# A change to a kernel

A Trainium2 kernel in raw Bass. Each change is traced through the code before it is run; then its result is given, and at the end why.

## The inputs

From the reference program:

~~~python
D_MODEL = 1024
BATCH = 1
SEQ = 1024
DEPTH = 2
PLE_DIM = 256
N_HEADS_DIFF = 4
DIFF_HEAD_DIM = 128
DIFF_HALF = DIFF_HEAD_DIM // 2
N_HEADS_FOX = 4
FOX_HEAD_DIM = 128
DIFF_W = N_HEADS_DIFF * DIFF_HEAD_DIM
FOX_W = N_HEADS_FOX * FOX_HEAD_DIM
MIX_W_EVEN = DIFF_W + FOX_W
EVEN_IN = 3 * DIFF_W + 3 * FOX_W + N_HEADS_FOX
Q_BLOCK = 128
GLA_HEADS = 4
GLA_DK = (D_MODEL // 2) // GLA_HEADS
GLA_DV = D_MODEL // GLA_HEADS
GLA_LOWRANK = 16
GLA_GATE_NORM = 16.0
GLA_CHUNK = 64
MIX_W_ODD = GLA_HEADS * GLA_DV
ODD_IN = 2 * GLA_HEADS * GLA_DK + 2 * GLA_HEADS * GLA_DV + GLA_LOWRANK
D_FF = 4 * D_MODEL
EPS = 1e-6
N_EVEN = (DEPTH + 1) // 2
N_ODD = DEPTH // 2
kernel_name = "hybrid_diff_fox_gla_trunk"
_drawn_inputs = setup_inputs
def setup_inputs(seed: int = 0) -> dict:
    key = jax.random.key(seed)
    ks = jax.random.split(key, 32)
    def nrm(k, shape, scale):
        return jax.random.normal(k, shape, jnp.float32) * scale
    def gain(k, shape):
        return 1.0 + 0.02 * jax.random.normal(k, shape, jnp.float32)
    return {
        "x": nrm(ks[0], (BATCH, SEQ, D_MODEL), 1.0),
        "p": nrm(ks[1], (DEPTH, BATCH, SEQ, PLE_DIM), 1.0),
        "norm_mix": gain(ks[2], (DEPTH, D_MODEL)),
        "norm_mlp": gain(ks[3], (DEPTH, D_MODEL)),
        "norm_ple": gain(ks[4], (DEPTH, D_MODEL)),
        "norm_final": gain(ks[5], (D_MODEL,)),
        "even_w_in": nrm(ks[6], (N_EVEN, D_MODEL, EVEN_IN), D_MODEL ** -0.5),
        "even_b_f": jax.random.uniform(ks[7], (N_EVEN, N_HEADS_FOX), jnp.float32, 1.0, 4.0),
        "lam_q1": nrm(ks[8], (N_EVEN, DIFF_HALF), 0.1),
        "lam_k1": nrm(ks[9], (N_EVEN, DIFF_HALF), 0.1),
        "lam_q2": nrm(ks[10], (N_EVEN, DIFF_HALF), 0.1),
        "lam_k2": nrm(ks[11], (N_EVEN, DIFF_HALF), 0.1),
        "diff_subln": gain(ks[12], (N_EVEN, DIFF_HEAD_DIM)),
        "even_w_o": nrm(ks[13], (N_EVEN, MIX_W_EVEN, D_MODEL), MIX_W_EVEN ** -0.5),
        "odd_w_in": nrm(ks[14], (N_ODD, D_MODEL, ODD_IN), D_MODEL ** -0.5),
        "odd_w_gk": nrm(ks[15], (N_ODD, GLA_LOWRANK, GLA_HEADS * GLA_DK), GLA_LOWRANK ** -0.5),
        "odd_b_gk": nrm(ks[16], (N_ODD, GLA_HEADS * GLA_DK), 0.1),
        "gla_onorm": gain(ks[17], (N_ODD, GLA_DV)),
        "odd_w_o": nrm(ks[18], (N_ODD, MIX_W_ODD, D_MODEL), MIX_W_ODD ** -0.5),
        "w_up": nrm(ks[19], (DEPTH, D_MODEL, D_FF), D_MODEL ** -0.5),
        "w_down": nrm(ks[20], (DEPTH, D_FF, D_MODEL), D_FF ** -0.5),
        "w_ple_gate": nrm(ks[21], (DEPTH, D_MODEL, D_MODEL), D_MODEL ** -0.5),
        "w_ple_proj": nrm(ks[22], (DEPTH, PLE_DIM, D_MODEL), PLE_DIM ** -0.5),
    }
def setup_inputs(seed=0):
    import zlib
    import numpy as np
    out = dict(_drawn_inputs(seed))
    spreads = {}
    factors = {'norm_ple': 49.634,
     'norm_final': 7.282,
     'lam_k1': 8.0,
     'lam_q2': 8.0,
     'diff_subln': 5.114,
     'odd_b_gk': 3.101,
     'gla_onorm': 30.901,
     'norm_mlp': 2.786}
    for name, (base, spread) in spreads.items():
        noise = np.random.default_rng([zlib.crc32(name.encode()), seed]).standard_normal(out[name].shape)
        drawn = base * np.exp(spread * noise) if base else spread * noise
        out[name] = __import__('jax').numpy.asarray(drawn.astype(out[name].dtype))
    for name, factor in factors.items():
        out[name] = (out[name] * factor).astype(out[name].dtype)
    return out
~~~

## The kernel

This version passes the check below. Parts that the changes do not touch are left out, as marked.

~~~python
from contextlib import ExitStack
import concourse.bass as bass
from concourse import mybir
from concourse.alu_op_type import AluOpType as ALU
F32 = mybir.dt.float32
F32R = mybir.dt.float32r
I32 = mybir.dt.int32
ACT = mybir.ActivationFunctionType
AX = mybir.AxisListType.X
ds = bass.ds
P = 128
D = 1024
SEQ = 1024
KT = D // P
HALF = SEQ // 2
NQT = SEQ // P
FF = 4 * D
CHUNKS = FF // HALF
UPS = HALF // P
FOLDED = CHUNKS - 1
PAIRS = KT // 2
BLOCKS = 7
# ... lines 23 to 63 left out
class Idx:
    def __init__(self, c, terms=()):
        self.c, self.terms = c, tuple(terms)
    def __add__(self, n):
        if isinstance(n, Idx):
            return Idx(self.c + n.c, self.terms + n.terms)
        return Idx(self.c + n, self.terms)
    def times(self, m):
        return Idx(self.c * m, [(k * m, r) for k, r in self.terms])
    def half(self):
        return Idx(self.c // 2, [(k // 2, r) for k, r in self.terms])
    @property
    def parity(self):
        assert all(k % 2 == 0 for k, _ in self.terms)
        return self.c % 2
    def at(self, add=0):
        v = self.c + add
        for k, r in self.terms:
            v = r * k + v
        return v
    def cols(self, n, scale=None, add=0):
        s = self.times(n if scale is None else scale)
        return ds(s.at(add), n)
# ... lines 87 to 115 left out
PLAN = [plan_layer(0), plan_layer(1)]
FOLD = [("A11", "B11", "A", True), ("S1", "T1", "D", True), ("A12", "B21", "A", False), ("S2", "T2", "B", True),
        ("S3", "T3", "E", True), ("S4", "B22", "D", False), ("A22", "T4", "E", True)]
W_BLOCK = [f[0] for f in FOLD]
X_BLOCK = [f[1] for f in FOLD]
A_RAW = {"A11": 0, "A12": 1, "A21": 2, "A22": 3}
S_RAW = {"S1": 0, "S2": 1, "S3": 2, "S4": 3}
# ... lines 123 to 125 left out
def folded_chunk(layer, c):
    return layer * FOLDED + c
def hid_base(layer, c):
    return layer * (2 * BLOCKS * FOLDED + 2 * UPS) + 2 * BLOCKS * c
def build_trunk(nc, x_t, p_t, panels, pairs, gains, b_f, lam_vec, g_sub, w_gk, b_gk, g_on, out_t):
    m_dram = nc.dram_tensor("level_masks", [P, 8 * P], F32, kind="Internal").ap()
    h_dram = nc.dram_tensor("h_spill", [KT, P, SEQ], F32, kind="Internal").ap()
    ctx = ExitStack()
    with ctx:
# ... lines 135 to 168 left out
        b_hi, b_lo, o_raw, pt_hi, pt_lo = m["b_hi"], m["b_lo"], m["o_raw"], m["pt_hi"], m["pt_lo"]
# ... lines 170 to 183 left out
        wraw = sb("wraw", [P, 2, KT, P])
# ... lines 185 to 192 left out
        zt, zs, cm, q1_rest = m["zt"], m["zs"], m["cm"], m["q1_rest"]
# ... lines 194 to 221 left out
        w_loaded = [sem("w_loaded0"), sem("w_loaded1")]
        w_hi_ready, w_lo_ready = sem("w_hi_ready"), sem("w_lo_ready")
        unit_ready, unit_free = sem("unit_ready"), sem("unit_free")
        x_hi_ready, x_lo_ready = sem("x_hi_ready"), sem("x_lo_ready")
        sq_ready, sq_added = sem("sq_ready"), sem("sq_added")
# ... lines 227 to 250 left out
        w_sums_ready, blk_hi_ready, blk_lo_ready = sem("w_sums_ready"), sem("blk_hi_ready"), sem("blk_lo_ready")
        fold_done, m1_ready, fold_read, fold_added = (sem("fold_done"), sem("m1_ready"), sem("fold_read"),
# ... lines 253 to 268 left out
            return hd.times(NQT) + (DIFF_HEADS * NQT + i)
        def second_halves(a, lv):
            hb = 64 >> lv
            return a.rearrange("p (b n) -> p b n", n=2 * hb)[:, :, hb:2 * hb]
        def state_c(c):
            return state[:, c % 2]
# ... lines 275 to 284 stand in the diff
        def _(sp):
            def load_panel(p):
                if not (isinstance(p.at(), int) and p.at() < 2):
                    sp.wait_ge(w_lo_ready, p.at(-1))
                sp.dma_start(wraw[:, p.parity].rearrange("p k m -> p (k m)"),
                             panels[p.cols(1)].rearrange("a p n -> p (a n)")).then_inc(w_loaded[p.parity], 16)
            def load_panels(first, count):
                if count % 2:
                    load_panel(Idx(first))
                    first, count = first + 1, count - 1
                with sp.Fori(0, count // 2) as i:
                    for s in range(2):
                        load_panel(Idx(first + s, [(2, i)]))
            for layer, st in enumerate(PLAN):
                if layer == 0:
                    load_panel(Idx(0))
                    sp.dma_start(h[:, 0], x_t[0]).then_inc(x_loaded[0], 16)
                    load_panel(Idx(1))
                    for o in range(2, KT, 2):
                        sp.dma_start(h[:, o], x_t[o]).then_inc(x_loaded[o], 16)
# ... lines 305 to 307 left out
                def wo_and_residual(o, first):
                    if first and layer == 1:
                        sp.wait_ge(gla_o, GLA_HEADS * NQT)
                        sp.wait_ge(h_spilled, 16 * KT)
                        residual(o, first)
                    for s in range(2):
                        load_panel(o + (st["wo"] + s))
                    if first and layer == 0:
                        sp.wait_ge(o_evacuated, 4 * HEADS + 1)
                    if not (first and layer == 1):
                        residual(o, first)
                def residual(o, first):
                    src = x_t if layer == 0 else h_dram
                    for s in range(2):
                        if not (first and layer == 0):
                            sp.wait_ge(h_loaded[s], (o.half() + 4 * layer).times(16).at())
                        sp.dma_start(h[:, (o + s).cols(1)].rearrange("p a n -> p (a n)"),
                                     src[(o + s).cols(1)].rearrange("a p n -> p (a n)")).then_inc(h_loaded[s], 16)
# ... lines 326 to 348 stand in the diff
                    if o < KT - FINAL_GP:
                        sp.wait_ge(final_ready, (KT - FINAL_GP) * half + o + 2)
                    else:
                        sp.wait_ge(final_gp, FINAL_GP * half + o - (KT - FINAL_GP) + 2)
                    sp.dma_start(out_t[o:o + 2, :, half_cols(half)].rearrange("a p n -> p a n"),
                                 h[:, o:o + 2, half_cols(half)]).then_inc(out_stored, 16)
            sp.wait_ge(out_stored, 16 * KT)
        @block.tensor
        def _(pe):
# ... lines 358 to 366 left out
            def unit(p, half, hi, lo, x_base=None, k_order=range(KT), places=range(KT), half_major=False):
                s, u = p.parity, p.times(2) + half
                if 0 in places:
                    if half == 0:
                        pe.wait_ge(w_lo_ready, p.at(1))
# ... lines 372 to 379 left out
                if KT - 1 in places:
                    last.then_inc(unit_ready, 1)
            def panel(p, hi, lo, x_base=None, norm=None, k_order=range(KT), begun=0, half_major=False):
                for half in range(2):
                    unit(p, half, hi, lo, x_base, k_order, range(begun, KT), half_major)
                    if norm is not None and half == 0:
                        norm_sums(norm)
# ... lines 387 to 394 left out
            def stage(p, count, hi, lo, x_base=None, norm=None, k_order=range(KT), begun=0, half_major=False):
                if x_base is not None:
                    for s in range(2):
                        first = s == 0
# ... lines 399 to 557 left out
            def rest_of_layer(layer):
# ... lines 559 to 561 left out
                def folded_pair(c, q):
                    pair = PAIRS * folded_chunk(layer, c) + q
                    read = 6 * (pair - 1)
                    for j, (_, _, bank, start) in enumerate(FOLD):
                        pe.wait_ge(blk_lo_ready, BLOCKS * pair + j + 1)
                        if j == 0 and pair:
                            pe.wait_ge(fold_read, read + 2)
                        if j == 1 and pair:
                            pe.wait_ge(fold_read, read + 5)
                        if j == 2:
                            pe.wait_ge(m1_ready, pair + 1)
                        if j == 4 and pair:
                            pe.wait_ge(fold_read, read + 6)
                        if j == 5:
                            pe.wait_ge(fold_read, read + 6 + 1)
                        if j == 6:
                            pe.wait_ge(fold_read, read + 6 + 4)
                        for kk in range(2):
                            if q == 0 and (j == 0 or kk == 1):
                                pe.wait_ge(hid_lo_ready, hid_base(layer, c) + BLOCKS * kk + j + 1)
                            last = product(BANK[bank], blk(whi, layer, j)[:, kk], blk(wlo, layer, j)[:, kk],
                                           hid_hi[:, j, kk], hid_lo[:, j, kk], start and kk == 0, kk == 1)
                        last.then_inc(fold_done, 1)
                def plain_pair(q):
                    n, first = st["down"] + q, PAIRS * layer + q
                    pe.wait_ge(w_lo_ready, n + 1)
                    for i in range(2):
                        for half in range(2):
                            if i == 0 and q:
                                pe.wait_ge(first_free, 2 * (first - 1) + half + 1)
                            if i == 1:
                                pe.wait_ge(unit_free, 2 * n + half - 1)
                            out = gemm_ps[:, half] if i else to_ps[:, half_cols(half)]
                            for o in range(UPS):
                                kk, r = o // 2, o % 2
                                if q == 0 and i == 0:
                                    pe.wait_ge(hid_lo_ready, hid_base(layer, FOLDED) + 2 * o + half + 1)
                                x, k = X_RAW[LOAN[r, half]], 2 * (2 * i + r) + kk
# ... lines 600 to 615 stand in the diff
                    s = p % 2
                    pe.wait_ge(w_lo_ready, p + 1)
                    if j == 0:
                        pe.wait_ge(p_lo_ready, layer + 1)
                    half = j // 2
                    wh = whi[:, s].rearrange("p k m -> p (k m)")
                    wl = wlo[:, s].rearrange("p k m -> p (k m)")
                    for e in range(2):
                        if j:
                            pe.wait_ge(unit_free, 2 * p + e - 1)
                        elif e == 1:
                            pe.wait_ge(norm_ms, 2 * (st["norm"] + 3))
# ... lines 628 to 633 left out
                        last.then_inc(unit_ready, 1)
                panel(Idx(st["gate"] + 5), b_hi, b_lo)
                stage(Idx(st["gate"] + 6), KT - 2, b_hi, b_lo)
            st = PLAN[0]
            pe.wait_ge(const_ready, 1)
            for k in range(KT):
                if k == KT - 1:
                    norm_sums(st["norm"])
                for p in range(2):
                    if k == 0:
                        pe.wait_ge(w_lo_ready, p + 1)
                    for half in range(2):
# ... lines 646 to 649 left out
                        if k == KT - 1:
                            last.then_inc(unit_ready, 1)
            pe.wait_ge(ph_ready, 1)
            for n, out in enumerate((s_ps[:, 1], gemm_ps[:].rearrange("p h n -> p (h n)"))):
                p = st["heads"] + 1 + n
                pe.wait_ge(w_lo_ready, p + 1)
                if n:
                    pe.wait_ge(unit_free, 2)
                for half in range(2):
# ... lines 659 to 661 left out
                    last.then_inc(unit_ready, 1)
# ... lines 663 to 682 left out
        def _(gp):
# ... lines 684 to 702 left out
            def add_squares(n, o, half):
                a = o.times(2) + (16 * n + half)
                gp.wait_ge(sq_ready, a.at(1))
                return a
            def tile_squares(n, o, first):
                for half in range(2):
                    a = add_squares(n, o, half)
                    if first:
                        if n >= 1:
                            gp.wait_ge(norm_sum, 2 * n)
                        nc.gpsimd.tensor_copy(sumsq[:, half], zs[:, half]).then_inc(sq_added, 1)
# ... lines 714 to 741 left out
            for layer, st in enumerate(PLAN):
# ... lines 743 to 751 left out
                def w_sum(c, q, name):
                    pair = PAIRS * folded_chunk(layer, c) + q
                    k = S_RAW[name]
                    if name == "S1":
                        gp.wait_ge(pair_loaded[q % 2], 16 * (2 * folded_chunk(layer, c) + q // 2 + 1))
                    if pair:
                        gp.wait_ge(blk_lo_ready, BLOCKS * (pair - 1) + W_BLOCK.index(name) + 1)
                    a11, a12, a21, a22 = (raw_blk(layer, q, n) for n in ("A11", "A12", "A21", "A22"))
                    if name in ("S2", "S4"):
                        gp.wait_ge(w_sums_ready, 4 * pair + k)
                    in0, in1, op = {"S1": (a21, a22, ALU.add), "S2": (w_sums[:, 0], a11, ALU.subtract),
                                    "S3": (a11, a21, ALU.subtract), "S4": (a12, w_sums[:, 1], ALU.subtract)}[name]
                    nc.gpsimd.tensor_tensor(w_sums[:, k], in0, in1, op).then_inc(w_sums_ready, 1)
                def x_sum(c, kk, which):
                    done = 8 * folded_chunk(layer, c) + 4 * kk
                    raw = 2 * UPS * (CHUNKS * layer + c) + 4 * kk
                    b11, b12, b21, b22 = (hid_raw[:, X_RAW[n], kk] for n in ("B11", "B12", "B21", "B22"))
                    t1, v = hid_raw[:, X_RAW["T1"], kk], hid_raw[:, X_RAW["T4"], kk]
# ... lines 770 to 776 left out
                def fold_add(c, q, o, half, u, read):
                    gp.wait_ge(fold_read, 6 * (PAIRS * folded_chunk(layer, c) + q) + read)
                    out = h[:, 2 * q + o, half_cols(half)]
                    nc.gpsimd.tensor_tensor(out, out, u, ALU.add).then_inc(fold_added, 1)
                for c in range(FOLDED):
                    x_sum(c, 0, SUMS_T1)
                    x_sum(c, 0, SUMS_V)
                    x_sum(c, 0, SUMS_T3)
                    x_sum(c, 0, SUMS_T4)
                    for name in S_RAW:
# ... lines 787 to 798 stand in the diff
                        if q:
                            fold_add(c, q - 1, 1, 0, u3[:], 6)
                        if 1 <= q < PAIRS - 1:
                            for name in ("S2", "S3", "S4"):
                                w_sum(c, q + 1, name)
                        fold_add(c, q, 1, 1, u3[:], 4)
                        fold_add(c, q, 0, 1, u2, 5)
                    fold_add(c, PAIRS - 1, 1, 0, u3[:], 6)
                all_squares(st["norm"] + 2)
                gp.wait_ge(unit_ready, 2 * st["gate"])
# ... lines 809 to 813 left out
                all_squares(st["norm"] + 3, spill if layer == 0 else None)
# ... lines 815 to 822 left out
        def _(act):
# ... lines 824 to 826 left out
            def w_hi(p):
                if p.at() is not None and isinstance(p.at(), int) and p.at() >= PANELS:
                    return
                act.wait_ge(w_loaded[p.parity], p.half().times(16).at(16))
                if not (isinstance(p.at(), int) and p.at() < 2):
                    act.wait_ge(unit_ready, p.times(2).at(-2))
                A(whi[:, p.parity], wraw[:, p.parity], ACT.Copy).then_inc(w_hi_ready, 1)
            def finish(n, o, half, next_hi):
                a = o.times(2) + (16 * n + half)
# ... lines 836 to 845 stand in the diff
                for half in range(2):
                    act.wait_ge(norm_sum, 2 * n + half + 1)
                    r = rstd[:, half_cols(half)]
                    A(r, s_ps[:, 0, half_cols(half)], ACT.Ln, scale=1.0 / D, bias=eps).then_inc(norm_ms, 1)
                    act.wait_ge(norm_ms, 2 * n + half + 1)
                    A(r, r, ACT.Exp, scale=-0.5).then_inc(norm_root, 1)
            def taker(share, first, work):
                taken = [0]
                def take(point):
                    for u in range(taken[0], share.complete(point)):
                        work(first + u // 2, u)
# ... lines 857 to 877 left out
            def attention(hd, diff, share, following, next_diff):
# ... lines 879 to 884 left out
                def exps(i, mp):
                    n = (i + 1) * P
                    act.wait_ge(negmax_ready, task(hd, i, mp, diff).at(1))
                    pair = mp if diff else i % 2
# ... lines 889 to 895 left out
                if not diff:
                    A(v_t[:], o_raw[:, hd.cols(1, scale=1, add=-SUB_LAG)].rearrange("p a n -> p (a n)"),
                      ACT.Square).then_inc(sub_sq, 1)
                if last_head:
                    act.wait_ge(unit_ready, 2 * PLAN[0]["wo"])
# ... lines 901 to 948 left out
            def output_gate(p, halves=(0, 1)):
                for half in halves:
                    act.wait_ge(unit_free, p.times(2).at(half + 1))
                    A(zs[:, half], zt[:, half], ACT.Sigmoid).then_inc(sig_ready, 1)
                ln_exp_tables()
            def gla_head(hd, share, first, following):
# ... lines 955 to 979 left out
                for t, dst in enumerate((dec, lev)):
                    last = A(dst[:], o_raw1[:, (hd.times(2) + t).cols(1)].rearrange("p a n -> p (a n)"), ACT.Square)
# ... lines 982 to 994 left out
            def rest_of_layer(layer):
                st = PLAN[layer]
                def wo(o):
                    for half in range(2):
                        act.wait_ge(unit_free, (o + st["wo"]).times(2).at(half + 1))
                        finish(st["norm"] + 1, o, half, b_hi)
                    w_hi(o + (st["wo"] + 2))
                pairs(KT, wo)
# ... lines 1003 to 1008 stand in the diff
                        A(hid_hi[:, x, kk], zt[:, half], ACT.Square).then_inc(hid_hi_ready, 1)
                    A(hid_raw[:, X_RAW[name], kk], zt[:, half], ACT.Square).then_inc(raw_ready, 1)
                def block_hi(c, kk, name):
                    done = 8 * folded_chunk(layer, c) + 4 * kk
                    if name == "T1":
                        act.wait_ge(x_sums_ready, done + SUMS_T1)
                    if name == "T2":
                        act.wait_ge(t2_ready, 2 * folded_chunk(layer, c) + kk + 1)
                    if name == "T3":
                        act.wait_ge(x_sums_ready, done + SUMS_T3)
                    if name == "B22":
                        act.wait_ge(raw_ready, 2 * UPS * (CHUNKS * layer + c) + 4 * kk + 4)
                    if name == "T4":
                        act.wait_ge(x_sums_ready, done + SUMS_T4)
                    A(hid_hi[:, X_BLOCK.index(name), kk], hid_raw[:, X_RAW[name], kk],
                      ACT.Copy).then_inc(hid_hi_ready, 1)
                def w_blk_hi(c, q, j):
                    pair, name = PAIRS * folded_chunk(layer, c) + q, W_BLOCK[j]
                    if name == "A11":
                        act.wait_ge(pair_loaded[q % 2], 16 * (2 * folded_chunk(layer, c) + q // 2 + 1))
                    if name in S_RAW:
                        act.wait_ge(w_sums_ready, 4 * pair + S_RAW[name] + 1)
# ... lines 1031 to 1037 stand in the diff
                    pair = PAIRS * folded_chunk(layer, c) + q
                    act.wait_ge(fold_done, BLOCKS * pair + 1)
                    if pair:
# ... lines 1041 to 1054 stand in the diff
                    w_hi(Idx(n + 3))
                    for name in ("T2", "T3", "B22", "T4"):
# ... lines 1057 to 1087 stand in the diff
                            if i == 0:
                                act.wait_ge(first_free, 2 * (PAIRS * layer + q) + half + 1)
                            else:
                                act.wait_ge(unit_free, 2 * (st["down"] + q) + half + 1)
                            finish(st["norm"] + 2, Idx(2 * q + i), half, b_hi)
                    w_hi(Idx(st["down"] + q + 2))
                act.wait_ge(p_loaded, 16 * (layer + 1))
                A(a_hi[:, 4:6], p_raw[:], ACT.Copy).then_inc(p_hi_ready, 1)
                norm_root_of(st["norm"] + 2)
                def sigmoid(p, o, half):
                    act.wait_ge(unit_free, p.times(2).at(half + 1))
                    act.wait_ge(sq_added, (o.times(2) + (16 * (st["norm"] + 3) + half)).at(-1))
                    A(zs[:, half], zt[:, half], ACT.Sigmoid).then_inc(sig_ready, 1)
                def finish_gated(o, half):
                    act.wait_ge(h_ready, o.times(2).at(16 * layer + half + 1))
                    finish(st["norm"] + 3, o, half, a_hi if layer == 0 else None)
# ... lines 1104 to 1170 left out
            act.wait_ge(unit_ready, 2 * st["wo"])
# ... lines 1172 to 1182 left out
        def _(dve):
            steps = Chain(dve, v_step)
            V = nc.vector
            def w_lo(p):
                if isinstance(p.at(), int) and p.at() >= PANELS:
                    return
                dve.wait_ge(w_hi_ready, p.at(1))
                V.tensor_tensor(wlo[:, p.parity], wraw[:, p.parity], whi[:, p.parity],
                                ALU.subtract).then_inc(w_lo_ready, 1)
            def tile_of(t, o, half):
                return t[:, o.cols(1), half_cols(half)].rearrange("p a n -> p (a n)")
            def split_lo(n, o, half, x, hi, lo):
                dve.wait_ge(x_hi_ready, x.at(1))
                V.scalar_tensor_tensor(tile_of(lo, o, half), tile_of(h, o, half), gcol[:, o.cols(1, add=KT * n)],
                                       tile_of(hi, o, half), ALU.mult, ALU.subtract).then_inc(x_lo_ready, 1)
# ... lines 1198 to 1201 left out
            def evacuate_raw(hd, u, src=None):
                p = hd.times(3) + (PLAN[0]["heads"] + u // 2)
                half = u % 2
                src = bank(half) if src is None else src
                dve.wait_ge(unit_ready, p.times(2).at(half + 1))
# ... lines 1207 to 1210 left out
                else:
                    V.tensor_tensor(dst, src, rstd[:, half_cols(half)], ALU.mult).then_inc(unit_free, 1)
# ... lines 1213 to 1347 left out
            def keep_gate(p, u):
                half = u % 2
                dve.wait_ge(unit_ready, p.times(2).at(half + 1))
# ... lines 1351 to 1357 left out
            def last_gates(p):
# ... lines 1359 to 1362 left out
                def evacuate(half):
                    dve.wait_ge(unit_ready, p.times(2).at(half + 1))
# ... lines 1365 to 1477 left out
            def rest_of_layer(layer):
                st = PLAN[layer]
                def wo(o):
                    for half in range(2):
# ... lines 1482 to 1484 left out
                        dve.wait_ge(unit_ready, u.at(1))
# ... lines 1486 to 1491 left out
                def relu(c, o, half):
                    n, raw = st["mlp"] + UPS * c + o, 2 * UPS * (CHUNKS * layer + c) + 2 * (o - 1) + half + 1
                    if raw > 0:
                        dve.wait_ge(raw_ready, raw)
                    dve.wait_ge(unit_ready, 2 * n + half + 1)
                    V.scalar_tensor_tensor(zt[:, half], bank(half), 0.0, rstd[:, half_cols(half)], ALU.max,
                                           ALU.mult).then_inc(unit_free, 1)
                def make_t2(c, kk):
                    f = folded_chunk(layer, c)
                    dve.wait_ge(raw_ready, 2 * UPS * (CHUNKS * layer + c) + 4 * kk + 4)
                    dve.wait_ge(x_sums_ready, 8 * f + 4 * kk + SUMS_V)
                    t = hid_raw[:, X_RAW["T2"], kk]
                    V.tensor_tensor(t, hid_raw[:, X_RAW["B22"], kk], t, ALU.subtract).then_inc(t2_ready, 1)
                def block_lo(c, kk, name):
                    j, sums = X_BLOCK.index(name), 8 * folded_chunk(layer, c) + 4 * kk
                    if name == "B11":
                        dve.wait_ge(x_sums_ready, sums + SUMS_T1)
                    if name == "B21":
                        dve.wait_ge(x_sums_ready, sums + SUMS_V)
                    if name == "B22":
                        dve.wait_ge(x_sums_ready, sums + SUMS_T4)
                    dve.wait_ge(hid_hi_ready, hid_base(layer, c) + BLOCKS * kk + j + 1)
                    V.tensor_tensor(hid_lo[:, j, kk], hid_raw[:, X_RAW[name], kk], hid_hi[:, j, kk],
                                    ALU.subtract).then_inc(hid_lo_ready, 1)
                def w_blk_lo(c, q, j):
                    pair, name = PAIRS * folded_chunk(layer, c) + q, W_BLOCK[j]
                    dve.wait_ge(blk_hi_ready, BLOCKS * pair + j + 1)
                    src = w_sums[:, S_RAW[name]] if name in S_RAW else raw_blk(layer, q, name)
                    V.tensor_tensor(blk(wlo, layer, j), src, blk(whi, layer, j),
                                    ALU.subtract).then_inc(blk_lo_ready, 1)
                def add_bank(c, q, j, o, half):
                    pair = PAIRS * folded_chunk(layer, c) + q
                    dve.wait_ge(fold_done, BLOCKS * pair + j + 1)
                    out = h[:, 2 * q + o, half_cols(half)]
                    V.tensor_tensor(out, BANK[FOLD[j][2]], out, ALU.add).then_inc(fold_read, 1)
                def make_u2(c, q):
                    pair = PAIRS * folded_chunk(layer, c) + q
                    dve.wait_ge(fold_done, BLOCKS * pair + 4)
                    dve.wait_ge(m1_ready, pair + 1)
                    if pair:
                        dve.wait_ge(fold_added, 3 * (pair - 1) + 2)
                    V.tensor_tensor(u2, BANK["B"], m1, ALU.add).then_inc(fold_read, 1)
                def make_u3(c, q):
                    pair = PAIRS * folded_chunk(layer, c) + q
                    dve.wait_ge(fold_done, BLOCKS * pair + 5)
                    dve.wait_ge(fold_read, 6 * pair + 3)
# ... lines 1538 to 1547 stand in the diff
                    block_lo(c, 0, "T1")
                    relu(c, 1, 1)
                    w_lo(Idx(n + 3))
                    block_lo(c, 0, "B21")
                    make_t2(c, 0)
                    block_lo(c, 0, "T2")
                    block_lo(c, 0, "T3")
                    relu(c, 2, 0)
# ... lines 1556 to 1592 stand in the diff
                        add_bank(c, q, 5, 0, 1)
                        later[4]()
# ... lines 1595 to 1623 stand in the diff
                norm_scale(n - 1)
                def gate_in(p, half):
                    dve.wait_ge(unit_ready, p.times(2).at(half + 1))
                    V.tensor_tensor(zt[:, half], bank(half), rstd[:, half_cols(half)], ALU.mult).then_inc(unit_free, 1)
                def gate_out(o, half):
                    g = o.times(2) + half
                    dve.wait_ge(sig_ready, g.at((0 if layer == 0 else SIG_GATE1) + 1))
                    steps.link(V.tensor_tensor(zt[:, half], zs[:, half], tile_of(pp, o, half), ALU.mult))
                    V.tensor_tensor(tile_of(h, o, half), tile_of(h, o, half), zt[:, half], ALU.add).then_inc(h_ready, 1)
                def next_lo(o, half):
                    if layer == 0:
                        split_lo(n, o, half, o.times(2) + (PLAN[1]["x_mix"] + half), a_hi, a_lo)
# ... lines 1636 to 1648 left out
                for j in range(4):
                    for e in range(2):
                        o = 4 * (j % 2) + 2 * e
                        dve.wait_ge(unit_ready, 2 * (st["ple"] + j) + e + 1)
# ... lines 1653 to 1692 left out
            for half in range(2):
                dve.wait_ge(unit_ready, half + 1)
# ... lines 1695 to 1725 left out
            for half in range(2):
                dve.wait_ge(unit_ready, 2 * st["mix"] + half + 1)
# ... lines 1728 to 1757 left out
def kernel(**inputs):
# ... lines 1759 to 1762 left out
    def panel(w):
        k, n = w.shape
        return w.reshape(k // P, P, n // P, P).transpose(2, 1, 0, 3).reshape(n // P, P, -1)
# ... lines 1766 to 1819 left out
~~~

## The check

Each version is built for the chip and then run in the instruction-level simulator with its race detector on. The run must end, and the outputs must be finite and agree with the reference within bounds. A version can fail by a data race, a semaphore race, a deadlock, NaN or inf, wrong values, a read of memory that it has not written, or a refusal by the build. The simulator fills memory that was never written with NaN and refuses most reads of bytes that still belong to an earlier tile.

## Change 1, to the kernel above

~~~diff
--- before.py
+++ after.py
@@ -275,10 +275,10 @@
         def map_rows(mp):
             return slice(64 * mp, 64 * mp + 64)
         def blk(t, layer, j):
-            return t[:, (PLAN[layer]["mlp"] + j // 4) % 2, (j % 4) * 2:(j % 4) * 2 + 2]
+            return t[:, (PLAN[layer]["mlp"] + 1 + j // 4) % 2, (j % 4) * 2:(j % 4) * 2 + 2]
         def raw_blk(layer, q, name):
             i = A_RAW[name]
-            return wraw[:, (PLAN[layer]["mlp"] + q) % 2, 2 * i:2 * i + 2]
+            return wraw[:, (PLAN[layer]["mlp"] + 1 + q) % 2, 2 * i:2 * i + 2]
         def half_cols(half):
             return slice(half * HALF, (half + 1) * HALF)
         @block.sync
@@ -326,23 +326,24 @@
                 wo_and_residual(Idx(0), True)
                 with sp.Fori(1, KT // 2) as i:
                     wo_and_residual(Idx(0, [(2, i)]), False)
-                for c in range(CHUNKS):
-                    for o in range(UPS):
-                        n = st["mlp"] + UPS * c + o
-                        if c and o < 2:
-                            sp.wait_ge(blk_lo_ready, BLOCKS * (PAIRS * folded_chunk(layer, c - 1) + 3 + o))
-                            sp.dma_start(wraw[:, n % 2].rearrange("p k m -> p (k m)"),
-                                         panels[n]).then_inc(w_loaded[n % 2], 16)
-                        else:
-                            load_panel(Idx(n))
-                    for q in range(PAIRS if c < FOLDED else 0):
+                for o in range(UPS):
+                    load_panel(Idx(st["mlp"] + o))
+                for c in range(FOLDED):
+                    n, last = st["mlp"] + UPS * (c + 1), PAIRS * folded_chunk(layer, c) + PAIRS - 1
+                    load_panel(Idx(n))
+                    for q in range(PAIRS):
                         pair = PAIRS * folded_chunk(layer, c) + q
                         if q < 2:
-                            sp.wait_ge(w_lo_ready, st["mlp"] + UPS * c + 2 + q + 1)
+                            sp.wait_ge(w_lo_ready, n + q)
                         else:
                             sp.wait_ge(blk_lo_ready, BLOCKS * (pair - 1))
-                        sp.dma_start(wraw[:, (st["mlp"] + q) % 2].rearrange("p k m -> p (k m)"),
+                        sp.dma_start(wraw[:, (st["mlp"] + 1 + q) % 2].rearrange("p k m -> p (k m)"),
                                      pairs[pair]).then_inc(pair_loaded[q % 2], 16)
+                    for o in (1, 2):
+                        sp.wait_ge(blk_lo_ready, BLOCKS * (last - 1 + o))
+                        sp.dma_start(wraw[:, (n + o) % 2].rearrange("p k m -> p (k m)"),
+                                     panels[n + o]).then_inc(w_loaded[(n + o) % 2], 16)
+                    load_panel(Idx(n + 3))
                 load_panels(st["down"], PAIRS + 4 + KT)
             for half in range(2):
                 for o in range(0, KT, 2):
@@ -600,16 +601,16 @@
                                 last = product(out, whi[:, n % 2, k], wlo[:, n % 2, k], hid_hi[:, x, kk],
                                                hid_lo[:, x, kk], o == 0, o == UPS - 1)
                             last.then_inc(unit_ready if i else first_ready, 1)
-                for c in range(CHUNKS):
-                    for o in range(UPS):
-                        first = c == 0 and o == 0
-                        panel(Idx(st["mlp"] + UPS * c + o), b_hi, b_lo, Idx(st["x_mlp"]) if first else None,
-                              st["norm"] + 1 if first else None)
+                panel(Idx(st["mlp"]), b_hi, b_lo, Idx(st["x_mlp"]), st["norm"] + 1)
+                for c in range(FOLDED):
+                    for o in range(1, UPS + 1):
+                        panel(Idx(st["mlp"] + UPS * c + o), b_hi, b_lo)
                     for q in range(PAIRS):
-                        if c < FOLDED:
-                            folded_pair(c, q)
-                        else:
-                            plain_pair(q)
+                        folded_pair(c, q)
+                for o in range(1, UPS):
+                    panel(Idx(st["mlp"] + UPS * FOLDED + o), b_hi, b_lo)
+                for q in range(PAIRS):
+                    plain_pair(q)
                 panel(Idx(st["gate"]), b_hi, b_lo, Idx(st["x_ple"]), st["norm"] + 2)
                 for j in range(4):
                     p = st["ple"] + j
@@ -787,12 +788,10 @@
                         w_sum(c, 0, name)
                     x_sum(c, 1, SUMS_T1)
                     x_sum(c, 1, SUMS_V)
-                    w_sum(c, 1, "S1")
-                    w_sum(c, 1, "S2")
                     x_sum(c, 1, SUMS_T3)
                     x_sum(c, 1, SUMS_T4)
-                    w_sum(c, 1, "S3")
-                    w_sum(c, 1, "S4")
+                    for name in S_RAW:
+                        w_sum(c, 1, name)
                     for q in range(PAIRS):
                         if 1 <= q < PAIRS - 1:
                             w_sum(c, q + 1, "S1")
@@ -836,10 +835,10 @@
                 src = h[:, o.cols(1), half_cols(half)].rearrange("p a n -> p (a n)")
                 if not (isinstance(a.at(), int) and a.at() < 2):
                     act.wait_ge(sq_added, a.at(-1))
-                A(zs[:, half], src, ACT.Square).then_inc(sq_ready, 1)
                 if next_hi is not None:
                     A(next_hi[:, o.cols(1), half_cols(half)].rearrange("p a n -> p (a n)"), src, ACT.Copy,
                       scale=gcol[:, o.cols(1, add=KT * n)]).then_inc(x_hi_ready, 1)
+                A(zs[:, half], src, ACT.Square).then_inc(sq_ready, 1)
             def ln_exp_tables():
                 nc.scalar.preload_act_table_set("natural_log_exp_and_others")
             def norm_root_of(n):
@@ -1003,6 +1002,8 @@
                 norm_root_of(st["norm"] + 1)
                 def square(c, o, half):
                     act.wait_ge(unit_free, 2 * (st["mlp"] + UPS * c + o) + half + 1)
+                    if c and o == 0 and half == 0:
+                        act.wait_ge(fold_done, BLOCKS * (PAIRS * folded_chunk(layer, c) - 1) + X_BLOCK.index("T3") + 1)
                     name, kk = LOAN[o % 2, half], o // 2
                     if c == FOLDED or name in ("B11", "B21"):
                         x = X_RAW[name] if c == FOLDED else X_BLOCK.index(name)
@@ -1031,7 +1032,7 @@
                     if q:
                         act.wait_ge(fold_done, BLOCKS * (pair - 1) + j + 1)
                     else:
-                        act.wait_ge(unit_ready, 2 * (st["mlp"] + UPS * c + 2 + j // 4) + 2)
+                        act.wait_ge(unit_ready, 2 * (st["mlp"] + UPS * c + 3 + j // 4) + 2)
                     src = w_sums[:, S_RAW[name]] if name in S_RAW else raw_blk(layer, q, name)
                     A(blk(whi, layer, j), src, ACT.Copy).then_inc(blk_hi_ready, 1)
                 def copy_m1(c, q):
@@ -1041,14 +1042,15 @@
                         act.wait_ge(fold_read, 6 * (pair - 1) + 3)
                     A(m1, BANK["A"], ACT.Copy).then_inc(m1_ready, 1)
                 def next_up(c, o):
-                    pair = PAIRS * folded_chunk(layer, c) + PAIRS - 1
-                    act.wait_ge(fold_done, BLOCKS * pair + (4 if o == 0 else BLOCKS))
-                    w_hi(Idx(st["mlp"] + UPS * (c + 1) + o))
+                    if c:
+                        pair = PAIRS * folded_chunk(layer, c) - 1
+                        act.wait_ge(fold_done, BLOCKS * pair + (4 if o == 1 else BLOCKS))
+                    w_hi(Idx(st["mlp"] + UPS * c + o))
                 for c in range(FOLDED):
                     n = st["mlp"] + UPS * c
                     square(c, 0, 0)
                     square(c, 0, 1)
-                    w_hi(Idx(n + 2))
+                    next_up(c, 2)
                     block_hi(c, 0, "T1")
                     square(c, 1, 0)
                     square(c, 1, 1)
@@ -1057,31 +1059,27 @@
                         block_hi(c, 0, name)
                     square(c, 2, 0)
                     square(c, 2, 1)
+                    w_hi(Idx(n + 4))
                     block_hi(c, 1, "T1")
-                    for j in range(4):
-                        w_blk_hi(c, 0, j)
                     square(c, 3, 0)
                     square(c, 3, 1)
-                    copy_m1(c, 0)
-                    block_hi(c, 1, "T2")
-                    block_hi(c, 1, "T3")
-                    block_hi(c, 1, "B22")
-                    w_blk_hi(c, 0, 4)
-                    block_hi(c, 1, "T4")
-                    w_blk_hi(c, 0, 5)
-                    w_blk_hi(c, 0, 6)
+                    for j, name in enumerate(("T2", "T3", "B22", "T4")):
+                        w_blk_hi(c, 0, j)
+                        block_hi(c, 1, name)
+                    for j in range(4, BLOCKS):
+                        w_blk_hi(c, 0, j)
                     for q in range(PAIRS):
-                        if q:
-                            copy_m1(c, q)
+                        copy_m1(c, q)
                         for j in range(BLOCKS if q < PAIRS - 1 else 0):
                             w_blk_hi(c, q + 1, j)
-                    next_up(c, 0)
-                    next_up(c, 1)
-                n = st["mlp"] + UPS * FOLDED
-                for o in range(UPS):
+                    next_up(c + 1, 1)
+                square(FOLDED, 0, 0)
+                square(FOLDED, 0, 1)
+                next_up(FOLDED, 2)
+                for o in range(1, UPS):
                     square(FOLDED, o, 0)
                     square(FOLDED, o, 1)
-                    w_hi(Idx(n + o + 2))
+                    w_hi(Idx(st["mlp"] + UPS * FOLDED + o + 2))
                 for q in range(PAIRS):
                     for i in range(2):
                         for half in range(2):
@@ -1538,10 +1536,10 @@
                     if pair:
                         dve.wait_ge(fold_added, 3 * (pair - 1) + 3)
                     V.tensor_tensor(u3[:], BANK["E"], u2, ALU.add).then_inc(fold_read, 1)
+                relu(0, 0, 0)
+                relu(0, 0, 1)
                 for c in range(FOLDED):
                     n = st["mlp"] + UPS * c
-                    relu(c, 0, 0)
-                    relu(c, 0, 1)
                     w_lo(Idx(n + 2))
                     relu(c, 1, 0)
                     block_lo(c, 0, "B11")
@@ -1556,37 +1554,34 @@
                     block_lo(c, 0, "B22")
                     block_lo(c, 0, "T4")
                     relu(c, 2, 1)
-                    for j in range(4):
-                        w_blk_lo(c, 0, j)
+                    w_lo(Idx(n + 4))
                     relu(c, 3, 0)
                     block_lo(c, 1, "B11")
                     block_lo(c, 1, "T1")
+                    relu(c, 3, 1)
                     block_lo(c, 1, "B21")
-                    relu(c, 3, 1)
                     make_t2(c, 1)
+                    w_blk_lo(c, 0, 0)
                     block_lo(c, 1, "T2")
+                    w_blk_lo(c, 0, 1)
+                    block_lo(c, 1, "T3")
+                    w_blk_lo(c, 0, 2)
+                    block_lo(c, 1, "B22")
+                    w_blk_lo(c, 0, 3)
+                    relu(c + 1, 0, 0)
+                    block_lo(c, 1, "T4")
+                    relu(c + 1, 0, 1)
+                    for j in range(4, BLOCKS):
+                        w_blk_lo(c, 0, j)
                     for q in range(PAIRS):
                         later = [lambda j=j: w_blk_lo(c, q + 1, j) for j in range(BLOCKS)]
                         if q == PAIRS - 1:
-                            later = [lambda: None] * 3 + [lambda: w_lo(Idx(n + UPS))] + [lambda: None] * 3
+                            later = [lambda: None] * 4 + [lambda: w_lo(Idx(n + UPS + 1))] + [lambda: None] * 2
                         add_bank(c, q, 1, 1, 1)
-                        if q == 0:
-                            block_lo(c, 1, "T3")
-                            w_blk_lo(c, 0, 4)
-                        else:
-                            later[0]()
+                        later[0]()
                         add_bank(c, q, 2, 0, 0)
-                        if q == 0:
-                            block_lo(c, 1, "B22")
-                            w_blk_lo(c, 0, 5)
-                        else:
-                            later[1]()
+                        later[1]()
                         make_u2(c, q)
-                        if q == 0:
-                            block_lo(c, 1, "T4")
-                            w_blk_lo(c, 0, 6)
-                            later[0]()
-                            later[1]()
                         later[2]()
                         make_u3(c, q)
                         later[3]()
@@ -1595,29 +1590,35 @@
                         add_bank(c, q, 6, 1, 0)
                         later[5]()
                         later[6]()
-                    w_lo(Idx(n + UPS + 1))
+                w_lo(Idx(st["mlp"] + UPS * FOLDED + 2))
                 for o in range(UPS):
                     for half in range(2):
-                        relu(FOLDED, o, half)
+                        if o:
+                            relu(FOLDED, o, half)
                         x, kk = X_RAW[LOAN[o % 2, half]], o // 2
                         dve.wait_ge(hid_hi_ready, hid_base(layer, FOLDED) + 2 * o + half + 1)
                         dve.wait_ge(raw_ready, 2 * UPS * (CHUNKS * layer + FOLDED) + 2 * o + half + 1)
                         V.tensor_tensor(hid_lo[:, x, kk], hid_raw[:, x, kk], hid_hi[:, x, kk],
                                         ALU.subtract).then_inc(hid_lo_ready, 1)
-                    w_lo(Idx(st["mlp"] + UPS * FOLDED + o + 2))
+                    if o:
+                        w_lo(Idx(st["mlp"] + UPS * FOLDED + o + 2))
                 dve.wait_ge(fold_added, 3 * PAIRS * folded_chunk(layer, FOLDED))
+                def split_of(t):
+                    split_lo(st["norm"] + 2, Idx(t // 2), t % 2, Idx(t + st["x_ple"]), b_hi, b_lo)
                 for q in range(PAIRS):
                     for i in range(2):
                         for half in range(2):
-                            o, out = Idx(2 * q + i), h[:, 2 * q + i, half_cols(half)]
+                            t, out = 4 * q + 2 * i + half, h[:, 2 * q + i, half_cols(half)]
                             if i == 0:
                                 dve.wait_ge(first_ready, 2 * (PAIRS * layer + q) + half + 1)
                                 V.tensor_tensor(out, to_ps[:, half_cols(half)], out, ALU.add).then_inc(first_free, 1)
                             else:
                                 dve.wait_ge(unit_ready, 2 * (st["down"] + q) + half + 1)
                                 V.tensor_tensor(out, bank(half), out, ALU.add).then_inc(unit_free, 1)
-                            split_lo(st["norm"] + 2, o, half, Idx(4 * q + 2 * i + half + st["x_ple"]), b_hi, b_lo)
+                            if t:
+                                split_of(t - 1)
                     w_lo(Idx(st["down"] + q + 2))
+                split_of(4 * PAIRS - 1)
                 n = st["norm"] + 3
                 dve.wait_ge(p_hi_ready, layer + 1)
                 V.tensor_tensor(a_hi[:, 6:8], p_raw[:], a_hi[:, 4:6], ALU.subtract).then_inc(p_lo_ready, 1)
~~~

### Trace

1. Hunks in order.
- `blk`/`raw_blk`: `mlp` becomes `mlp + 1`, flipping the `whi`/`wlo`/`wraw` slot.
- SP: each chunk's panel 4 loads before the pairs, panels 5 and 6 behind `blk_lo_ready`.
- PE: panel 0 of chunk c+1 runs before chunk c's pairs.
- GP: the pair-1 sums follow all `x_sum` calls.
- `finish`: Copy (`x_hi_ready`) now precedes Square (`sq_ready`).
- ACT: new `fold_done` wait in `square`; slot wait +3; `next_up`; new order.
- DVE: relu of (c+1, 0) moves before the fold; new order; `split_lo` lags one tile.

2. `wraw`. Let m = `st["mlp"]`, c = 0. Loads: m..m+3, then m+4. `load_panel(m+4)` waits `w_lo_ready` m+3, so m+2, the slot's last content, is split. Pair 0 goes to slot (m+1)%2 after `w_lo_ready` m+4, so m+3 is split. Pair 1 goes to slot m%2 after m+5, so m+4 is split. Pair 2 waits 7·(pair−1), so pair 0 is fully split; every S block's `blk_lo` implies that GP read its raw data. Panel m+5 waits 7·last (pair 2 split, same slot); m+6 waits 7·(last+1). m+7 waits `w_lo_ready` m+6. Last trip c = 6: m+28, pairs, m+29, m+30, m+31, then `down`. No slot is overwritten early. The per-parity load order is unchanged, so `w_loaded` counts hold.

3. `whi`/`wlo`. Blocks j 0..3 take slot (m+1)%2 after `unit_ready` 2(m+4c+3)+2, the end of panel 4c+3; j 4..6 wait for panel 4c+4. `next_up(c+1, 1)` writes (m+1)%2 after `fold_done` 7·pair+4, so j 0..3 of the last pair are read. `next_up(c+1, 2)` waits all seven. ACT order is m+2, m+3, m+4, m+5, m+6; DVE order is `w_lo` n+2, n+3, n+4, n+5 (as `later[4]` at q = 3), then n+6. Tail: ACT m+30, 31, 32, 33; DVE the same. Both sequences match.

4. Does `zt` survive? `relu(c+1, 0, 0)` waits `raw_ready` 8(c+1)−1, which is `square(c, 3, 0)`; half 1 waits 8(c+1). For c = 0 in layer 0 the value is not positive and is skipped. The data then lies in `zt` through the fold. Other fold writers include `m1`, `u2`, `u3`. The definitions of `m1` and `u2` are left out. In the earlier order `relu(c+1, 0, ...)` followed the last fold step with no `fold_added` wait while GP could still read `u2`, which argues against `u2` being in `zt`. `m1` is not settled by that argument.

5. Does panel m+4's result in `gemm_ps` survive the fold? `BANK` is left out. E and D are read by the last `add_bank` calls, and the earlier next panel waited on no `fold_read`, so they are not in `gemm_ps`. For A and B this argument gives no equal proof, though `to_ps` and `s_ps` exist outside `gemm_ps`. This stays open on a hidden line, with no visible fault.

6. `hid_hi` overwrite. `square(c+1, 0, 0)` waits `fold_done` 7·(4·fc−1)+5: blocks 0..4 of the last pair. The B11 write is index 0; `block_hi T1` is index 1. Blocks T2..T4 and the o = 1 squares come after `next_up(c, 2)`, which waits all seven. Half 1 has no wait of its own but follows half 0 in ACT's strict FIFO. In chunk FOLDED the index is `X_RAW[name]`; that table is left out, and the bound is safe for indices up to 4. Raw kk = 0 readers: the last pair's progress implies q = 0 passed all `hid_lo_ready` waits, hence every DVE and GP use. `hid_lo` of FOLDED follows `w_lo(m+30)`, whose `w_hi` followed all seven blocks.

7. Counters. `hid_hi_ready` per kk remains B11, T1, B21, T2, T3, B22, T4; with kk = 1 starting at `square(c, 2, 0)`, counts 8..14. `hid_lo_ready` has the same order. `raw_ready` remains o-major. `blk_hi`/`blk_lo` run 0..6 per pair. `fold_read` remains add 1, add 2, u2, u3, add 5, add 6.

8. Deadlock, c = 0. PE panel m+4 needs `w_lo(m+4)`, after `relu(0, 2, 1)`; ACT `w_hi(m+4)` follows `square(2, 1)` and needs panel m+2 only. GP's pair-0 sums need pair 0 loaded, which needs `w_lo(m+3)`, already earlier. ACT then interleaves w_blk 0, T2, w_blk 1, T3, w_blk 2, B22, w_blk 3, T4; DVE consumes in that order. `relu(1, 0, 0)` needs panel m+4, which PE issues before any fold. `copy_m1(0)` is behind blocks 4..6, which need only panel m+4 and sums. PE j = 2 waits for it; DVE `add_bank` 2 waits behind that. No cycle.

9. GP: is pair 1 late? Its S4 waits `blk_lo_ready` 7·pair0+6, issued by DVE before the q loop. Pair 1's load waits for `w_lo(m+4)`, also earlier. At q = 1, `w_sum(2, S1)` waits for pair 2, loaded after pair 0's seven splits; then `fold_add` releases `make_u3`. At q = 3, `w_lo(m+5)` needs panel m+5, released by pair 2's splits, done at q = 1. Progress holds. T3/T4 for kk = 1 lose the interposed pair-1 sums; their own waits are left out, though kk = 0 has no interposed sums either.

10. `finish`. `x_hi_ready` no longer implies that Square read `h`. The next writers of `h` are the fold adds and `gate_out`, both behind `rstd`, which needs `norm_sum`, which needs every square. `zs` is still protected by `sq_added` a−1, placed before both activations. The Trainium skill (PSUM page) gives ScalarE and VectorE strict FIFO queues, but the cross-engine cases here close on semaphores.

11. `split_of`. t = 4q+2i+half; t//2 = 2q+i, t%2 = half, x = t + `x_ple`: same sixteen calls, the last after the loop. `first_free`/`unit_free` now precede the split of t−1, and for each `finish` ACT needs only them from DVE. `zs` is rewritten only after DVE's `fold_added` wait. Relu count for FOLDED: o = 0 done in c = 6, o = 1..3 in the tail; eight in all.

12. Weighing. Slots, counts and progress close as far as the waits are printed. The riskiest new access is the early `square(c+1, 0, ...)` into `hid_hi`, closed by the new `fold_done` wait apart from the unseen `X_RAW`; next is the long stay of panel 4c+4 in `gemm_ps` and `zt`, resting on unseen aliases. With no visible fault, a pass is the forecast; a data race would be the likeliest failure.

Verdict before the run: it passes the check (chance of passing: 82 in 100).

### Result

The version passed the check. It also gave the right result on a Trainium2 chip.

## Why change 1 passed

A near version deadlocked:

~~~text
DeadlockException: Deadlock detected!
simulate(): machine quiescent with 10 timeline(s) still parked — deadlock:
  Core 0: ACT waits for PL, PL waits for DVE, DVE waits for ACT.
  The program has branches, so an instruction said to be still to come may never run.
  Core 0: ACT is stuck at I-15717 (Activation, kernel.py:1026): x_sums_ready (Sem181) is 6 and must be >= 7. PL I-13399 (TensorTensor, kernel.py:777) would add 1, but comes 2 instructions after I-13396, where PL is stuck; 105 more instructions would add to it.
[cut]
~~~

From that version to this one:

~~~diff
--- before.py
+++ after.py
@@ -789,10 +789,8 @@
                     x_sum(c, 1, SUMS_T1)
                     x_sum(c, 1, SUMS_V)
-                    w_sum(c, 1, "S1")
-                    w_sum(c, 1, "S2")
                     x_sum(c, 1, SUMS_T3)
                     x_sum(c, 1, SUMS_T4)
-                    w_sum(c, 1, "S3")
-                    w_sum(c, 1, "S4")
+                    for name in S_RAW:
+                        w_sum(c, 1, name)
                     for q in range(PAIRS):
                         if 1 <= q < PAIRS - 1:
~~~

The riskiest place is Pool's queue order against ACT's new interleaving for c = 0. ACT now issues `w_blk_hi(c, 0, 0)`, T2, block 1, T3, block 2, B22, block 3, T4. The T3 copy waits `x_sums_ready` at `done + SUMS_T3`. In the message that is "is 6 and must be >= 7", which fits kk = 1 (`done` = 4).

In the near version Pool met `w_sum(c, 1, "S1")` and `w_sum(c, 1, "S2")` before `x_sum(c, 1, SUMS_T3)`. S1 needs `blk_lo_ready` 2, which is reachable. S2 is `W_BLOCK` index 3 and needs 4, so `w_blk_lo(c, 0, 3)`, whose `w_blk_hi` stands behind T3 on ACT. DVE likely waits in `block_lo(c, 1, "T3")`. The message prints the cycle ACT, PL, DVE; that PL's I-13396 is S2 is likely, not named.

This version runs both `x_sum` calls first, then `for name in S_RAW: w_sum(c, 1, name)`. S4's `blk_lo_ready` wait, 6, holds back no sum that ACT needs for those blocks. In the kernel before the change the old order was safe because ACT issued `w_blk_hi(c, 0, j)` for j 0..3 before T2 and T3.

The deciding rule, that each queue's order plus its waits must form no cycle, comes from the code and the message. The chip run was also right.

The trace in hindsight. Steps 8 and 9 decided it, but incompletely: step 9 checked pair 1's S4 at 6 and never traced S2 at 4 against ACT's T3, the cycle that the moved lines remove. It noted only that T3/T4 "lose the interposed pair-1 sums".

Step 10 is false: "The next writers of `h` are the fold adds and `gate_out`". The `residual` DMAs of layer 1 also write `h` after the last norm of layer 0; the first of them follows the `gla_o` and `h_spilled` waits.

Steps 4 and 5 rested on the left-out `m1`, `u2` and `BANK`; step 6 on `X_RAW`, step 7 on `LOAN`. The passing run shows no conflict there in the simulator, and the chip result was right. The other recounted numbers hold.

To carry over. When one engine's order of waits is interleaved anew, trace the producer engine's queue too: for each wait placed ahead of a needed increment, check that what satisfies it does not stand behind the consumer of that increment.
